# A change to a kernel

A Trainium2 kernel in raw Bass. Each change is traced through the code before it is run; then its result is given, and at the end why.

## The inputs

From the reference program:

~~~python
D_MODEL = 1024
BATCH = 1
SEQ = 512
DEPTH = 1
MIX_WIDTH = D_MODEL // 2
DN_HEADS = 4
DN_DIM = MIX_WIDTH // DN_HEADS
DN_CONV = 5
CHUNK = 64
POOL_WINDOWS = (2, 4, 8, 16)
POOL_GROUPS = 4
POOL_DIM = MIX_WIDTH // POOL_GROUPS
ML_HEADS = 4
ML_V_DIM = MIX_WIDTH // ML_HEADS
ML_QK_DIM = ML_V_DIM // 2
N_BRANCH = 3
N_EXPERTS = 32
N_GROUPS = 8
EXPERTS_PER_GROUP = N_EXPERTS // N_GROUPS
TOP_K = 2
D_EXPERT = D_MODEL // 2
MOE_BLOCK = 128
LN_EPS = 1e-5
NORM_EPS = 1e-6
SPLITS = (3 * MIX_WIDTH,
          MIX_WIDTH,
          2 * DN_HEADS,
          2 * DN_HEADS,
          MIX_WIDTH,
          ML_HEADS * ML_QK_DIM,
          ML_HEADS * ML_QK_DIM,
          MIX_WIDTH,
          MIX_WIDTH,
          2 * ML_HEADS,
          2 * ML_HEADS,
          N_BRANCH * D_MODEL)
D_IN_PROJ = sum(SPLITS)
kernel_name = 'hybrid_gdn_pool_mlstm_grouped_moe_encoder'
~~~

The reference program's inputs, by name, type and shape:

~~~text
x: float32 [1, 512, 1024]
ln_in_g: float32 [1024]
ln_in_b: float32 [1024]
w_in: float32 [1, 1024, 7200]
dn_conv_w: float32 [1, 5, 1536]
dn_a_log: float32 [1, 8]
dn_dt_bias: float32 [1, 8]
dn_norm_w: float32 [1, 512]
pool_w: float32 [1, 4, 128, 128]
pool_scale: float32 [1, 512]
ml_gate_b: float32 [1, 16]
ml_norm_w: float32 [1, 512]
w_branch: float32 [1, 3, 512, 1024]
w_out: float32 [1, 1024, 1024]
ln_mix_g: float32 [1, 1024]
ln_mix_b: float32 [1, 1024]
router_w: float32 [1024, 32]
router_b: float32 [32]
moe_w1: float32 [1, 32, 1024, 512]
moe_w3: float32 [1, 32, 1024, 512]
moe_w2: float32 [1, 32, 512, 1024]
ln_ffn_g: float32 [1, 1024]
ln_ffn_b: float32 [1, 1024]
~~~

## The kernel

This version passes the check below. Parts that the changes do not touch are left out, as marked.

~~~python
import concourse.bass as bass
from concourse import mybir
from concourse.alu_op_type import AluOpType as ALU
from contextlib import ExitStack
import numpy as np
F32 = mybir.dt.float32
F32R = mybir.dt.float32r
I32 = mybir.dt.int32
ACT = mybir.ActivationFunctionType
AX = mybir.AxisListType
P = 128
SEQ, DM = 512, 1024
NT = SEQ // P
KT = DM // P
MW = DM // 2
NH = 4
# ... lines 17 to 21 left out
NE, NG = 32, 8
EPG = NE // NG
FE = DM // 2
SLOTS = 64
WC = KT * FE
HALF = WC // 2
# ... lines 28 to 38 stand in the diff
    j = np.arange(P)[:, None]
    upto, after = (j <= i), (j >= i)
    cols = {"ident": np.eye(P), "ones": np.ones((P, P)), "before": j < i}
    cols["down"] = np.tile(np.arange(NG, 0, -1.0), (P, 1))
    cols["place"] = np.tile(np.arange(4.0), (P, 1))
    cols["count"] = np.tile(np.arange(float(SLOTS)), (P, 1))
    cols["steps"] = np.tile(SLOTS * np.arange(1.0, SEQ // SLOTS), (P, 1))
    token = np.arange(NT)[None, :, None] * P + j[:, :, None]
    row = np.stack([np.concatenate([token, 2 * token + k], axis=2) for k in range(2)], axis=1)
# ... lines 48 to 53 stand in the diff
            first_j, first_i = (j // b) % 2 == 0, (i // b) % 2 == 0
            cols[f"level{d}_{b}"] = same & (first_j & ~first_i if d == 0 else first_i & ~first_j)
    edge = np.zeros((P, 4, 16))
    for g, win in enumerate((2, 4, 8, 16)):
        half = win // 2
# ... lines 59 to 62 left out
    cols["edge"] = edge.reshape(P, 64)
    return {k: np.asarray(v, np.float32) for k, v in cols.items()}
CONST = constants()
COFF, NCONST = {}, 0
for _key, _table in CONST.items():
    COFF[_key] = (NCONST, _table.shape[1])
    NCONST += _table.shape[1]
PRODUCTS = ((0, 0), (0, 1), (1, 0))
class Chain:
    def __init__(self, eng, sem):
        self.eng, self.sem, self.n, self.base = eng, sem, 0, 0
    def add(self, ins):
        self.n += 1
        ins.then_inc(self.sem, 1)
        return ins
    def wait(self):
        self.eng.wait_ge(self.sem, self.base + self.n)
    def link(self, ins):
        self.add(ins)
        self.wait()
def bc(ap, dim, n):
    v = ap.unsqueeze(dim)
    shape = list(v.shape)
    shape[dim] = n
    return v.to_broadcast(shape)
SM_CONV, SM_NORM, SM_W, SM_BIAS, SM_RB, SM_RW = 0, 60, 72, 328, 360, 392
SM_COLS = 392 + KT * NE
def hybrid_encoder(nc, x, ln_in_g, ln_in_b, w_in, pool_w, w_branch, w_out, ln_mix_g, ln_mix_b,
                   moe_w1, moe_w3, moe_w2, ln_ffn_g, ln_ffn_b, const, small, out):
    root = ExitStack()
    stages = [[]]
    def sem(name):
        stages[-1].append(nc.alloc_semaphore(name))
        return stages[-1][-1]
# ... lines 97 to 110 left out
    h2_dram = nc.dram_tensor("h2_dram", (SEQ, DM), F32, kind="Internal").ap()
    h_dram = nc.dram_tensor("h_dram", (SEQ, DM), F32, kind="Internal").ap()
    kept_dram = nc.dram_tensor("kept_dram", (2, KT, P, SEQ), F32, kind="Internal").ap()
    y_dram = nc.dram_tensor("y_dram", (2 * SEQ, DM), F32, kind="Internal").ap()
    with root:
        def sb(stack, name, shape, dt=F32, side=None):
# ... lines 117 to 123 stand in the diff
            a, n = COFF[name]
            return cst[0:rows, a:a + n]
        ident, ones = cn("ident"), cn("ones")
        h2 = sb(root, "h2", [P, NT, DM])
        mixer = ExitStack()
# ... lines 129 to 149 left out
        front(nc, sem, sb, pb, cn, locals())
        next_stage()
        mlstm(nc, sem, sb, pb, cn, locals())
        next_stage()
        mstack.close()
        deltanet(nc, sem, sb, pb, cn, locals())
# ... lines 156 to 159 left out
        back(nc, sem, sb, pb, cn, locals())
def layer_norm_dve(dve, chain, src, stats, mv, rstd, nmr, x_ready, stats_ready, std_ready, scale_ready,
                   norm_ready, gmul_ready, g, ln_in, lag):
    for step in range(NT + lag):
# ... lines 164 to 189 left out
def front(nc, sem, sb, pb, cn, v):
    x, w_in, small, const = v["x"], v["w_in"], v["small"], v["const"]
    cst, sml, epsc, yT, qkT = (v[k] for k in ("cst", "sml", "epsc", "yT", "qkT"))
# ... lines 193 to 195 left out
    ident, ones = v["ident"], v["ones"]
    st = ExitStack()
    with st:
# ... lines 199 to 223 left out
        ident_in, const_in, small_in, ln_in = sem("ident_in"), sem("const_in"), sem("small_in"), sem("ln_in")
# ... lines 225 to 231 left out
        stats_ready, std_ready, scale_ready, norm_ready, gmul_ready, h_ready = (
            sem(f"ln1_{n}") for n in ("stats", "std", "scale", "norm", "gmul", "h"))
# ... lines 234 to 261 left out
        with nc.Block() as block:
            @block.sync
            def _(sp_):
                for t in range(NT):
                    sp_.dma_start(h[:, t, :], x[t * P:(t + 1) * P, :]).then_inc(x_in[t], 16)
                    if t == 0:
                        sp_.dma_start(lng, v["ln_in_g"].to_broadcast([P, DM])).then_inc(ln_in, 16)
                        sp_.dma_start(lnb, v["ln_in_b"].to_broadcast([P, DM])).then_inc(ln_in, 16)
                        sp_.dma_start(cst[:, 0:P], const[:, 0:P]).then_inc(ident_in, 16)
# ... lines 271 to 277 stand in the diff
                            sp_.dma_start(v["h_dram"][t * P:(t + 1) * P, :], h[:, t, :]).then_inc(h_out, 16)
                        sp_.wait_ge(h_out, 16 * NT)
                        sp_.wait_ge(turned, 2 * NT)
                    if c >= 4:
                        wait_low(sp_, c - 2)
                    sp_.dma_start(raw_room(c), w_rows[:, :, at:at + W]).then_inc(chunk_in[c % 2], 16)
            @block.tensor
            def _(pe):
                pe.wait_ge(ident_in, 16)
                for n in range(2 * NT):
                    t, half = n // 2, n % 2
                    pe.wait_ge(h_ready, t + 1)
                    for k in range(4):
                        last = pe.transpose(gate_banks[n][:, k * P:(k + 1) * P], h[:, t, 4 * half + k::KT], ident)
# ... lines 292 to 337 left out
                pe.wait_ge(const_in, 16)
# ... lines 339 to 390 left out
            def _(act):
                act.wait_ge(eps_set, 1)
                def copy_turned(t):
                    for half in range(2):
                        act.wait_ge(turned, 2 * t + half + 1)
                        act.activation(h_part[0][:, 4 * half:4 * half + 4, t * P:(t + 1) * P],
                                       gate_banks[2 * t + half][:, :].rearrange("p (k s) -> p k s", k=4), ACT.Copy).then_inc(turn_copied, 1)
                def high(c):
# ... lines 399 to 403 left out
                    act.activation(w_part[c % 2][0], raw_room(c), ACT.Copy).then_inc(w_high, 1)
# ... lines 405 to 413 left out
                act.activation(ws_part[0], sml[:, SM_W:SM_W + KT * 32].rearrange("p (k n) -> p k n", k=KT), ACT.Copy).then_inc(ws_high, 1)
                def token_gates():
                    act.wait_ge(small_proj, 1)
                    act.activation(ab[:, :, :], gps[:, 0:128].rearrange("p (t n) -> p t n", t=NT), ACT.Copy).then_inc(small_copied, 1)
# ... lines 418 to 426 left out
                def gates(n):
                    if n == 4:
                        act.wait_ge(rows_proj, 1)
                        act.activation(nrm[0:32, 0, :], rps[0][0:32, :], ACT.Copy).then_inc(rows_copied, 1)
# ... lines 431 to 433 left out
                def copy_qkv(n):
# ... lines 435 to 437 left out
                    act.activation(raw[:, n % 3, 2:2 + SEQ], pj[n % 3][:, :], ACT.Copy).then_inc(proj_copied, 1)
# ... lines 439 to 469 left out
                def root(m):
# ... lines 471 to 475 left out
                def token_copy(m):
                    act.wait_ge(tok_turned, m + 1)
                    dst = (kTok if m < 4 else vTok)[:, m % 4, :, :]
                    act.activation(dst, tp[m % 2][:, :].rearrange("p (h e) -> p h e", h=NH), ACT.Copy).then_inc(tok_copied, 1)
# ... lines 480 to 490 left out
                for n in range(20, 24):
# ... lines 492 to 495 left out
                    act.activation(up[:, 8:8 + SEQ], pj[n % 3][:, :], ACT.Copy).then_inc(proj_copied, 1)
# ... lines 497 to 516 left out
            def _(dve):
# ... lines 518 to 529 left out
                def low(c):
# ... lines 531 to 533 left out
                    dve.tensor_tensor(w_part[c % 2][1], raw_room(c), w_part[c % 2][0].bitcast(F32), ALU.subtract).then_inc(w_low_dve, 1)
                for n in range(2 * NT):
# ... lines 536 to 540 left out
                    dve.tensor_tensor(h_part[1][at], gate_banks[n][:, :].rearrange("p (k s) -> p k s", k=4),
                                      h_part[0][at].bitcast(F32), ALU.subtract).then_inc(turn_low, 1)
                low(1)
                dve.wait_ge(ws_high, 1)
                dve.tensor_tensor(ws_part[1], sml[:, SM_W:SM_W + KT * 32].rearrange("p (k n) -> p k n", k=KT),
                                  ws_part[0].bitcast(F32), ALU.subtract).then_inc(ws_low, 1)
                def gates():
# ... lines 548 to 564 left out
                    dve.tensor_tensor(gg[:, :, 8:16], sp[:, 2, :, 8:16], sp[:, 1, :, 8:16], ALU.subtract).then_inc(gates_done, 1)
# ... lines 566 to 568 left out
                    for t in range(1, NT):
                        u = NT - 1 - t
                        first = dve.tensor_tensor(others[:, t, 0:4], others[:, t - 1, 0:4], gg[:, t - 1, 8:12], ALU.add)
                        second = dve.tensor_tensor(others[:, u, 4:8], others[:, u + 1, 4:8], gg[:, u + 1, 12:16], ALU.add)
# ... lines 573 to 575 left out
                        else:
                            first.then_inc(gates_done, 1)
                            second.then_inc(gates_done, 1)
# ... lines 579 to 597 left out
                dve.tensor_tensor(acol[:, :, :], gg[:, :, 16:24], cum[:, :, 16:24], ALU.subtract).then_inc(a_done, 1)
# ... lines 599 to 622 left out
            def _(pool):
# ... lines 624 to 633 left out
                for c in POOL_LOW:
                    pool.wait_ge(proj_done, 2 * (c - 1))
                    pool.wait_ge(w_high, c + 1)
                    pool.tensor_tensor(w_part[c % 2][1], raw_room(c), w_part[c % 2][0].bitcast(F32), ALU.subtract).then_inc(w_low_pool, 1)
                chain.wait()
                edge = cn("edge").rearrange("p (g n) -> p g n", g=4)
                pool.wait_ge(const_in, 16)
                for g in range(4):
# ... lines 642 to 655 left out
                    pool.tensor_tensor(yT[:, 1, g, :], w, up[:, 8:8 + SEQ], ALU.subtract).then_inc(pooled, 1)
                    pool.wait_ge(pooled, g + 1)
def mlstm(nc, sem, sb, pb, cn, v):
    sml, epsc, yT, mq, mvx, mrow, acol, emx = (v[k] for k in ("sml", "epsc", "yT", "mq", "mvx", "mrow", "acol", "emx"))
    ident = v["ident"]
    st = ExitStack()
    with st:
# ... lines 663 to 680 left out
        with nc.Block() as block:
# ... lines 682 to 690 left out
            def _(pe):
# ... lines 692 to 698 left out
                def spread(n):
# ... lines 700 to 736 left out
            def _(act):
                def copy_scores(h):
                    if h >= 2:
                        act.wait_ge(weighted, 2 * (h - 1))
                    for j in range(NT):
                        n = 4 * h + j
                        act.wait_ge(score_done, n + 1)
                        act.activation(scores[:, h % 2, j, :], qb[n % 2][:, :], ACT.Copy).then_inc(score_copied, 1)
# ... lines 745 to 779 left out
            def _(dve):
                chain = Chain(dve, dve_chain)
                def diag(n):
# ... lines 783 to 786 left out
                    dve.scalar_tensor_tensor(mdiag[:, n % 2, :, :], mb[n % 2][:, :].rearrange("p (j i) -> p j i", j=NT), -1.0,
                                             bc(neg, 1, NT), ALU.mult, ALU.add).then_inc(diag_ready, 1)
# ... lines 789 to 828 left out
                def norm(h):
                    for t in range(NT):
                        g = h * NT + t
                        o = hs[:, t, h, :]
                        dve.tensor_scalar(o, o, mv[:, g, 0:1], rstd[:, g:g + 1], ALU.subtract, ALU.mult).then_inc(mnormed, 1)
# ... lines 834 to 839 left out
                for h in range(NH):
                    place(h)
                    if h + 2 < NH:
                        norm(h + 2)
            @block.gpsimd
            def _(pool):
                v["zero_last"](pool)
def deltanet(nc, sem, sb, pb, cn, v):
    sml, epsc, yT, qkT, kTok, vTok, beta, cum, gg = (
        v[k] for k in ("sml", "epsc", "yT", "qkT", "kTok", "vTok", "beta", "cum", "gg"))
    ident, ones = v["ident"], v["ones"]
    st = ExitStack()
    NB = 2 * NT
    BATCH = [(m % 2, m // 2 if m % 2 == 0 else NT - 1 - m // 2) for m in range(NB)]
    with st:
        def four(name, n):
# ... lines 856 to 861 stand in the diff
        gw, bw = v["gw"], v["bw"]
        w_rows, w_branch = v["w_rows"], v["w_branch"]
        h_part = v["h_part"]
        gws = sb(st, "gws", [P, 2, 2, KT, P], F32R)
# ... lines 866 to 870 left out
        pr = [pb(st, f"pr{i}") for i in range(2)]
# ... lines 872 to 874 left out
        (gr_done, kk_done, qk_done, turn_done, dif_ready, dec_ready, egr_ready, qe_ready, kk_used, mt_ready, tt_ready,
         at_ready, tn_copied) = (sem("dn_" + n) for n in (
             "gr_done", "kk_done", "qk_done", "turn_done", "dif_ready", "dec_ready", "egr_ready", "qe_ready", "kk_used",
             "mt_ready", "tt_ready", "at_ready", "tn_copied"))
        ot_ready, y1_done, y1_copied, p2_done, t_updated, again_done, again_copied = (
            sem("dn_" + n) for n in ("ot_ready", "y1_done", "y1_copied", "p2_done", "t_updated", "again_done", "again_copied"))
        ks_done, r_ready, tr_done, vn_ready, ds_done, o_done, s_updated, o_taken = (
            sem("dn_" + n) for n in ("ks_done", "r_ready", "tr_done", "vn_ready", "ds_done", "o_done", "s_updated", "o_taken"))
# ... lines 883 to 888 stand in the diff
        gw_high, gw_low = sem("dn_gw_high"), sem("dn_gw_low")
# ... lines 890 to 910 stand in the diff
        fill = []
# ... lines 912 to 920 stand in the diff
            mixed.append(op)
            seen += slot(op)
            upto = min(len(fill), int(len(fill) * seen / whole + 0.5))
            mixed += fill[given:upto]
# ... lines 925 to 933 stand in the diff
            return ap[:, :].rearrange("p (h e) -> p h e", h=NH)
        def halves(ap, l, side):
# ... lines 936 to 941 stand in the diff
            return 2 * c + r - 1
        with nc.Block() as block:
            @block.sync
            def _(sp):
                def load_gate(g):
                    c, r = g // 3, (1, 2, 0)[g % 3]
                    at = C_G + r * DM + c * P
# ... lines 949 to 981 left out
            def _(pe):
                pe.wait_ge(s_zero, 2)
                for op in order:
# ... lines 985 to 1007 left out
                        continue
                    kind, m = op[0], op[1]
                    d, t = BATCH[m]
                    tri = cn("upto" if d == 0 else "after")
# ... lines 1012 to 1017 stand in the diff
                                             start=True, stop=True)
                        last.then_inc(gr_done, 1)
                        for h in range(NH):
                            last = pe.matmul(pr[1][:, tile(h)], qkT[:, 1, h, tile(t)], qkT[:, 1, h, tile(t)],
                                             start=True, stop=True)
                        last.then_inc(kk_done, 1)
                    elif kind == "attn":
                        pe.wait_ge(dif_ready, m + 1)
                        pe.wait_ge(egr_ready, m + 1)
                        for h in range(NH):
# ... lines 1028 to 1036 stand in the diff
                    elif kind == "y1":
                        l = op[2]
                        i = at_level(m, l)
                        pe.wait_ge(ot_ready, i + 1)
# ... lines 1041 to 1047 stand in the diff
                                             halves(tn[:, m % 4, :, :], l, d)[:, h], start=True, stop=True)
                        last.then_inc(y1_done, 1)
                    elif kind == "p2":
                        l = op[2]
                        pe.wait_ge(y1_copied, at_level(m, l) + 1)
                        pe.wait_ge(y1_cleared, at_level(m, l) + 1)
                        for h in range(NH):
                            last = pe.matmul(packed(lv[d], 1, l)[:, h], y1s[:, d, h, :],
                                             halves(tt[:, m % 4, :, :], l, 1 - d)[:, h], start=True, stop=True)
                        last.then_inc(p2_done, 1)
                    elif kind == "again":
                        l = op[2]
                        pe.wait_ge(t_updated, at_level(m, l) + 1)
                        for h in range(NH):
                            last = pe.transpose(lv[d][:, tile(h)], tt[:, m % 4, h, :], ident)
# ... lines 1063 to 1071 left out
                    elif kind == "read":
# ... lines 1073 to 1078 left out
                        if m >= NB // 2 + 2:
                            pe.wait_ge(oroot_done, m - NB // 2 - 1)
# ... lines 1081 to 1084 left out
                    elif kind == "solve":
                        pe.wait_ge(r_ready, m + 1)
                        pe.wait_ge(t_updated, at_level(m, NL - 1) + 1)
# ... lines 1088 to 1104 left out
            def _(act):
                act.wait_ge(eg_arg, 1)
                act.activation(eg[:, :, :, :], eg[:, :, :, :], ACT.Exp).then_inc(eg_ready, 1)
                def high(g):
# ... lines 1109 to 1113 left out
                    act.activation(gw_part[g % 2][0], gw[g % 2], ACT.Copy).then_inc(gw_high, 1)
                high(0)
                high(1)
                for op in order:
                    if op[0] == "fill":
                        what, c, r, k = op[1:]
                        if what == "gate" and k == KT - 1:
# ... lines 1121 to 1126 left out
                            else:
# ... lines 1128 to 1130 left out
                                elif c >= 1:
# ... lines 1132 to 1135 left out
                    kind, m = op[0], op[1]
                    d, t = BATCH[m]
                    if kind == "gram":
                        act.wait_ge(gr_done, m + 1)
                        if m >= 4:
                            act.wait_ge(o_done, m - 3)
# ... lines 1142 to 1147 stand in the diff
                    elif kind == "again":
                        l = op[2]
                        act.wait_ge(again_done, at_again(m, l) + 1)
                        act.activation(halves(tn[:, m % 4, :, :], l, d), halves(heads(lv[d]), l, d), ACT.Copy).then_inc(again_copied, 1)
                    elif kind == "y1":
                        act.wait_ge(y1_done, at_level(m, op[2]) + 1)
                        act.wait_ge(y1_cleared, at_level(m, op[2]) + 1)
                        act.activation(halves(y1s[:, d, :, :], op[2], d), packed(lv[d], 0, op[2]),
                                       ACT.Copy).then_inc(y1_copied, 1)
                    elif kind == "write" and m < NB // 2:
                        act.wait_ge(o_done, m + 1)
                        act.activation(oT[:, :, tile(t)], heads(sc[m % 2]), ACT.Copy).then_inc(o_taken, 1)
                    elif kind == "norm":
                        n = m - NB // 2
# ... lines 1162 to 1164 left out
                        act.activation(mt[:, m % 4, :, :], oT[:, :, tile(t)], ACT.Square).then_inc(osq_done, 1)
# ... lines 1166 to 1171 left out
            def _(dve):
# ... lines 1173 to 1179 left out
                def low(g):
# ... lines 1181 to 1185 left out
                    dve.tensor_tensor(gw_part[g % 2][1], gw[g % 2], gw_part[g % 2][0].bitcast(F32), ALU.subtract).then_inc(gw_low, 1)
                low(0)
                low(1)
                for op in order:
# ... lines 1190 to 1208 left out
                    kind, m = op[0], op[1]
                    d, t = BATCH[m]
                    col = slice(4 * d, 4 * d + 4)
                    if kind == "gram":
# ... lines 1213 to 1216 left out
                        chain.link(dve.tensor_tensor(dd, heads(pr[0]), bc(cum[:, t, col], 2, P), ALU.subtract))
                        dve.tensor_tensor(dd, dd, bc(cn("neg_fwd" if d == 0 else "neg_bwd"), 1, NH), ALU.add).then_inc(dif_ready, 1)
                        dve.wait_ge(kk_done, m + 1)
                        dve.wait_ge(dec_ready, m + 1)
                        if m >= 4:
                            dve.wait_ge(ot_ready, at_level(m - 4, NL - 1) + 1)
                            dve.wait_ge(tr_done, m - 3)
# ... lines 1224 to 1233 stand in the diff
                            dve.wait_ge(o_done, m - 3)
                        dve.tensor_tensor(at[:, m % 4, :, :], heads(pr[0]), at[:, m % 4, :, :], ALU.mult).then_inc(at_ready, 1)
                    elif kind == "p2":
                        l = op[2]
                        dve.wait_ge(p2_done, at_level(m, l) + 1)
                        old = halves(tt[:, m % 4, :, :], l, 1 - d)
                        dve.tensor_tensor(old, old, packed(lv[d], 1, l), ALU.subtract).then_inc(t_updated, 1)
                    elif kind == "read":
# ... lines 1242 to 1244 left out
                        chain.link(dve.tensor_tensor(r, heads(sc[m % 2]), bc(eg[:, t, 0, col], 2, DV), ALU.mult))
                        dve.tensor_tensor(r, vTok[:, t, :, :], r, ALU.subtract).then_inc(r_ready, 1)
                    elif kind == "solve":
                        dve.wait_ge(tr_done, m + 1)
                        chain.link(dve.tensor_tensor(vn[:, d, :, :], heads(sc[m % 2]), bc(beta[:, t, col], 2, DV), ALU.mult))
                        if m >= 2:
                            dve.wait_ge(ds_done, m - 1)
                        dve.tensor_tensor(vnd[:, d, :, :], vn[:, d, :, :], bc(eg[:, t, 1, col], 2, DV), ALU.mult).then_inc(vn_ready, 1)
# ... lines 1253 to 1261 left out
                    elif kind == "norm":
                        r, o = tn[:, m % 4, :, :], oT[:, :, tile(t)]
                        dve.wait_ge(o_taken, m + 1)
                        dve.wait_ge(oroot_done, m - NB // 2 + 1)
                        chain.link(dve.reciprocal(r, r))
                        chain.link(dve.tensor_tensor(r, r, o, ALU.mult))
                        chain.link(dve.tensor_tensor(r, r, bc(sml[:, SM_NORM:SM_NORM + NH], 2, P), ALU.mult))
                        dve.tensor_tensor(yT[:, 0, :, tile(t)], yT[:, 0, :, tile(t)], r, ALU.mult).then_inc(y_done, 1)
            @block.gpsimd
            def _(pool):
                v["zero_last"](pool)
                for op in order:
                    if op[0] == "fill":
                        continue
                    kind, m = op[0], op[1]
                    d, t = BATCH[m]
# ... lines 1278 to 1283 stand in the diff
                        if i >= 2:
                            pool.wait_ge(p2_done, i - 1)
                        pool.memset(y1s[:, d, :, :], 0.0).then_inc(y1_cleared, 1)
                        pool.wait_ge(mt_ready, m + 1)
                        if i >= 2:
                            pool.wait_ge(y1_done, i - 1)
                        pool.tensor_tensor(ot[:, i % 2, :, :], mt[:, m % 4, :, :], bc(cn(f"level{d}_{LEVELS[l]}"), 1, NH),
# ... lines 1291 to 1299 left out
def carve(room, *sizes):
    views, at = [], 0
    for n in sizes:
        views.append(room[:, at:at + n])
        at += n
    return views
def back(nc, sem, sb, pb, cn, v):
    w_in, w_branch, w_out = v["w_in"], v["w_branch"], v["w_out"]
    cst, sml, epsc, yT, h2 = (v[k] for k in ("cst", "sml", "epsc", "yT", "h2"))
    ident, ones = v["ident"], v["ones"]
# ... lines 1310 to 1312 left out
    TE = NT * NE
    st = ExitStack()
    with st:
# ... lines 1316 to 1321 left out
        with ExitStack() as last:
            yr = sb(last, "yr", [P, NT, 2, DM])
        whi, wlo = sb(st, "whi", [P, NSPLIT, HALF], F32R), sb(st, "wlo", [P, NSPLIT, HALF], F32R)
        xg = sb(st, "xg", [SLOTS, 2, DM])
# ... lines 1326 to 1328 left out
        ys = sb(st, "ys", [SLOTS, 2, DM])
        rows_all = sb(st, "rows_all", [SLOTS, 2, NE + OVER], I32)
        flag = sb(st, "flag", [1, 1 + OVER], I32)
        gate_tok = sb(st, "gate_tok", [P, 2, NT])
        stats, mv, rstd = sb(st, "stats2", [P, NT, 2, 6]), sb(st, "mv2", [P, NT, 2]), sb(st, "rstd2", [P, NT])
        onek = sb(st, "onek", [P, 2, NT, NE])
        wo = raw[:, 8:12, :].rearrange("p (r a) (b n) -> p r (a b) n", r=2, n=512)
# ... lines 1336 to 1342 stand in the diff
            small_a, TE, TE, TE, 5 * NE, NE, 2 * NT * 2 * NE, 2 * NT * SLOTS)
        gw_col, bw_col = carve(place_one, KT * NE, KT * NE)
        lgt, pk, hi, lo, g3, gm, gts, sums, gcol, bcol, bias = carve(
            small_b, TE, 2 * TE, 2 * NT * NG, 2 * NT * NG, 3 * NT * NG, 2 * NT, 6 * NT * NG, 2 * NE, KT, KT, NE)
# ... lines 1347 to 1380 left out
        class Count:
            def __init__(self, sem, base=0):
                self.sem, self.base = sem, base
        class Signals:
            def __init__(self, first=None):
                units = len(weight_units(NE))
                self.by_name = {}
                def put(name, total):
                    self.by_name[name] = Count(sem("moe_" + name)) if first is None else Count(first.by_name[name].sem, total)
# ... lines 1390 to 1418 left out
        def wait(eng, count, value):
            if value > 0:
                eng.wait_ge(count.sem, count.base + value)
# ... lines 1422 to 1466 left out
        def tensor_program(pe, S, count, between=None):
# ... lines 1468 to 1474 left out
            def first_products(e, which, half):
# ... lines 1476 to 1484 left out
                for kk in range(4):
                    lhs = xs[:, e % 2, 4 * half + kk, :, :].rearrange("p a s -> p (a s)")
                    cols = slice(kk * FE, (kk + 1) * FE)
# ... lines 1488 to 1502 left out
            def second_products(e, half):
# ... lines 1504 to 1508 left out
                for kk in range(2):
                    k = 2 * half + kk
                    for c in range(2):
                        cols = slice(kk * DM + c * 512, kk * DM + c * 512 + 512)
# ... lines 1513 to 1533 left out
        def scalar_program(act, S, count):
            units = weight_units(count)
            def high(u):
# ... lines 1537 to 1541 left out
                act.activation(whi[:, u % NSPLIT, :], raw[:, room, :], ACT.Copy).then_inc(S.hi_done.sem, 1)
            def x_high(e):
                wait(act, S.x_turned, e + 1)
                wait(act, S.split_used, 4 * (e - 1))
                act.activation(xs[:, e % 2, :, 0, :], tx[:, :].rearrange("p (k s) -> p k s", k=KT), ACT.Copy).then_inc(S.xhi_done.sem, 1)
            def copy_h1(e):
                wait(act, S.split_used, 4 * e + 2)
                wait(act, S.h1_turned, e)
                act.activation(hc[:, 0, :], hb[0][:, :], ACT.Copy).then_inc(S.h1_copied.sem, 1)
            def copy_h3(e):
                wait(act, S.split_used, 4 * e + 4)
                wait(act, S.h3_turned, e)
                act.activation(hc[:, 1, :], hb[1][:, :], ACT.Copy).then_inc(S.h3_copied.sem, 1)
# ... lines 1555 to 1558 left out
            def take_y(e):
                wait(act, S.w2_used, 2 * e + 2)
                wait(act, S.scattered[e % 2], 16 * (e // 2))
                for c in range(2):
                    act.activation(ys[:, e % 2, c * 512:c * 512 + 512], yb[c][0:SLOTS, :], ACT.Copy).then_inc(S.y_ready.sem, 1)
# ... lines 1564 to 1581 left out
        def vector_program(dve, S, count, begun=0, between=None):
            units = weight_units(count)
            def low(u):
# ... lines 1585 to 1588 left out
                dve.tensor_tensor(wlo[:, u % NSPLIT, :], raw[:, room, :], whi[:, u % NSPLIT, :].bitcast(F32), ALU.subtract).then_inc(S.lo_done.sem, 1)
            def x_low(e):
                wait(dve, S.xhi_done, e + 1)
                dve.tensor_tensor(xs[:, e % 2, :, 1, :], tx[:, :].rearrange("p (k s) -> p k s", k=KT),
                                  xs[:, e % 2, :, 0, :].bitcast(F32), ALU.subtract).then_inc(S.xlo_done.sem, 1)
            def sum_h1(e):
                wait(dve, S.h1_turned, e + 1)
                wait(dve, S.silu_done, e)
                dve.tensor_reduce(s1[:, :, :], gb[0][:, :].rearrange("p (f a s) -> p f s a", f=FT, a=2), AX.X, ALU.add).then_inc(S.h1_summed.sem, 1)
            def product(e):
                wait(dve, S.h3_turned, e + 1)
                dve.tensor_reduce(s3[:, :, :], gb[1][:, :].rearrange("p (f a s) -> p f s a", f=FT, a=2), AX.X, ALU.add).then_inc(S.h3_summed.sem, 1)
# ... lines 1601 to 1627 left out
        with nc.Block() as block:
            @block.sync
            def _(sp):
                for row, col in ((v["ln_mix_g"], gcol), (v["ln_mix_b"], bcol)):
                    sp.dma_start(col, row.rearrange("o (p k) -> (o p) k", k=KT)).then_inc(col_in, 16)
# ... lines 1633 to 1637 left out
                sp.dma_start(lng, v["ln_mix_g"].to_broadcast([P, DM])).then_inc(ln_in, 16)
                sp.dma_start(lnb, v["ln_mix_b"].to_broadcast([P, DM])).then_inc(ln_in, 16)
# ... lines 1640 to 1650 left out
                def between(q):
                    if q == 6 * 8:
                        sp.wait_ge(over_ready, 1)
                        sp.dma_start(gf, v["ln_ffn_g"].to_broadcast([P, DM])).then_inc(lnf_in, 16)
                        sp.dma_start(bf, v["ln_ffn_b"].to_broadcast([P, DM])).then_inc(lnf_in, 16)
# ... lines 1656 to 1668 left out
            def _(pe):
# ... lines 1670 to 1690 left out
                def turn(t):
# ... lines 1692 to 1727 left out
                pe.matmul(cp[:, TE:TE + NE], ones, earlier[:, NT, :], start=True, stop=True).then_inc(pos_done, 1)
# ... lines 1729 to 1748 left out
            def _(act):
                for t in range(NT):
                    def copy_turned(half):
                        act.wait_ge(turned, 2 * t + half + 1)
                        act.activation(hT[:, 4 * half:4 * half + 4, t * P:(t + 1) * P],
                                       gp[half][:, :].rearrange("p (k s) -> p k s", k=4), ACT.Copy).then_inc(turn_copied, 1)
# ... lines 1755 to 1762 left out
                act.activation(sco, lgt, ACT.Sigmoid).then_inc(score_done, 1)
# ... lines 1764 to 1772 left out
            def _(dve):
# ... lines 1774 to 1794 left out
                dve.tensor_tensor(wc, wc, bc(cp[:, AT_SUMS:AT_SUMS + NE], 1, KT), ALU.subtract).then_inc(router_set, 1)
# ... lines 1796 to 1882 left out
                row = cn("row").rearrange("p (i c) -> p i c", c=2)
# ... lines 1884 to 1894 left out
                for k in range(2):
                    i = slice(NT * k, NT * k + NT)
                    dve.tensor_tensor(place_one[:, i, :], bc(posk[:, i], 2, SLOTS), bc(cn("count"), 1, NT), ALU.is_equal).then_inc(place_done, 1)
# ... lines 1898 to 1988 left out
def kernel(**inputs):
# ... lines 1990 to 1996 left out
    column = lambda t: _np.reshape(t, (-1, P)).T
# ... lines 1998 to 2023 left out
~~~

## The check

Each version is built for the chip and then run in the instruction-level simulator with its race detector on. The run must end, and the outputs must be finite and agree with the reference within bounds. A version can fail by a data race, a semaphore race, a deadlock, NaN or inf, wrong values, a read of memory that it has not written, or a refusal by the build. The simulator fills memory that was never written with NaN and refuses most reads of bytes that still belong to an earlier tile. The race detector takes semaphore waits and drains, with what follows from them, as order. Queue order serves between TensorE's matmuls and transposes, except in the row-tile case below; on another engine it does not order a compute instruction's write after an earlier compute instruction's read, whatever the distance. It also counts as data races, when nothing orders them, two engines on one PSUM bank and 32-partition quadrant, reads included; two matmuls from different row tiles of one tiling mode into one bank and quadrant; and two Pool instructions in which different Q7 cores both read or both write the same 16 partitions, the cores being counted from each operand's start partition. A wait on an engine's compute instruction covers its earlier compute instructions. Most reads of SBUF or PSUM bytes last written under another tensor's name are refused, padding included.

## Change 1, to the kernel above

~~~diff
--- before.py
+++ after.py
@@ -28,11 +28,13 @@
 NRAW, NSPLIT = 12, 3
 OVER = (2 * SEQ) // SLOTS
 FAR = 4096
+TE_COLS = NT * NE + 6 * NT
 NEG = -1.0e30
 OFF = np.cumsum([0, 3 * MW, MW, 2 * NH, 2 * NH, MW, NH * QK, NH * QK, MW, MW, 2 * NH, 2 * NH, 3 * DM])
 C_Q, C_K, C_V, C_Z, C_A, C_U, C_MQ, C_MV, C_MO, C_I, C_G = (
     0, MW, 2 * MW, int(OFF[1]), int(OFF[2]), int(OFF[4]), int(OFF[5]), int(OFF[7]), int(OFF[8]), int(OFF[9]), int(OFF[11]))
-LEVELS = [1, 2, 4, 8, 16, 32, 64]
+BASE = 8
+LEVELS = [8, 16, 32, 64]
 NL = len(LEVELS)
 def constants():
     i = np.arange(P)[None, :]
@@ -48,6 +50,8 @@
     cols["row"] = row.reshape(P, 2 * NT * 2) - FAR
     cols.update({"upto": upto, "after": after,
                  "neg_fwd": np.where(upto, 0.0, NEG), "neg_bwd": np.where(after, 0.0, NEG)})
+    cols["block"] = i // BASE == j // BASE
+    cols["within"] = j % BASE == np.arange(BASE)[None, :]
     for d in range(2):
         for b in LEVELS:
             same = (i // (2 * b)) == (j // (2 * b))
@@ -117,7 +121,7 @@
             return stack.enter_context(nc.sbuf_tensor(name, shape, dt, side=side))
         def pb(stack, name, shape=(P, 512), dt=F32):
             return stack.enter_context(nc.psum_tensor(name, list(shape), dt))
-        cst = sb(root, "cst", [P, NCONST])
+        cst = sb(root, "cst", [P, COFF["upto"][0] + 2 * DM + TE_COLS])
         sml = sb(root, "sml", [P, SM_COLS])
         epsc = sb(root, "epsc", [P, 4])
         def cn(name, rows=P):
@@ -271,7 +275,7 @@
                 for c, at in enumerate(starts):
                     if c == 2:
                         sp_.dma_start(sml[:, :], small).then_inc(small_in, 16)
-                        sp_.dma_start(cst[:, P:], const[:, P:]).then_inc(const_in, 16)
+                        sp_.dma_start(cst[:, P:NCONST], const[:, P:]).then_inc(const_in, 16)
                         sp_.dma_start(pw[:, :, :], v["pool_w"].rearrange("g c d -> c g d")).then_inc(pw_in, 16)
                         for t in range(NT):
                             sp_.wait_ge(h_ready, t + 1)
@@ -856,6 +860,11 @@
             return sb(st, name, [P, n, NH, P])
         mt, tt, tn, at, qe = (four(name, 4) for name in ("mt", "tt", "tn", "at", "qe"))
         ot, rhs = four("ot", 2), four("rhs", 2)
+        DIR_B, DIR_T = NH * BASE * BASE + BASE * BASE, NH * BASE + BASE
+        own, prod, inv = carve(v["cst"][:, NCONST:], 2 * NH * BASE, 2 * NH * BASE, 3 * DIR_T)
+        own, prod = (r.rearrange("p (d h j) -> p d h j", d=2, h=NH) for r in (own, prod))
+        facts = sb(st, "facts", [P, 2 * DIR_B + 4 * BASE * BASE - BASE])
+        wide = facts[:, 0:2 * NH * BASE * BASE].rearrange("p (g k j) -> p g k j", k=BASE, j=BASE)
         y1s = four("y1s", 2)
         stage = v["h2"][:, 3, :].rearrange("p (a s) -> p a s", a=2)
         sig = sb(st, "sigd", [P, SEQ])
@@ -883,6 +892,7 @@
         eg_arg, eg_ready, s_zero = sem("dn_eg_arg"), sem("dn_eg_ready"), sem("dn_s_zero")
         osq_done, osum_done, oroot_done, y_done = (sem("dn_" + n) for n in ("osq", "osum", "oroot", "y"))
         dve_chain, y1_cleared = sem("dn_dve_chain"), sem("dn_y1_cleared")
+        masked, spread, base_done, base_copied = (sem("dn_" + n) for n in ("masked", "spread", "base_done", "base_copied"))
         gw_in, bw_in = [sem(f"dn_gw_in{i}") for i in range(2)], [sem(f"dn_bw_in{i}") for i in range(2)]
         gate_done, branch_done, sig_done, gated, kept_done, next_bw = (
             sem("dn_" + n) for n in ("gate_done", "branch_done", "sig_done", "gated", "kept_done", "next_bw"))
@@ -890,21 +900,25 @@
         kept_out = [sem(f"dn_kept_out{i}") for i in range(2)]
         order = []
         for m in range(2):
-            order += [("gram", m), ("attn", m), ("turn", m)]
+            order += [("gram", m), ("attn", m)]
+        order += [("spread", 0), ("base", 0), ("solve_base", 0), ("turn", 0), ("turn", 1)]
         for p in range(NT):
             a, b = 2 * p, 2 * p + 1
-            for l in range(1, NL):
+            for l in range(NL):
                 order += [("y1", a, l), ("y1", b, l)]
-                if p >= 1 and l <= 3:
-                    order += [(("read", "solve", "write")[l - 1], m) for m in (a - 2, b - 2)]
-                if l == 4:
+                if p >= 1 and l <= 2:
+                    order += [(("read", "solve", "write")[l], m) for m in (a - 2, b - 2)]
+                if l == 3:
                     order += [("norm", m) for m in (a - 2, b - 2) if m >= NB // 2]
                 if p + 1 < NT:
-                    order += {3: [("gram", a + 2)], 4: [("attn", a + 2), ("turn", a + 2)],
-                              5: [("gram", b + 2)], 6: [("attn", b + 2), ("turn", b + 2)]}.get(l, [])
+                    order += {0: [("gram", a + 2)], 1: [("attn", a + 2), ("gram", b + 2)],
+                              2: [("attn", b + 2)], 3: [("base", p + 1)]}[l]
                 order += [("p2", a, l), ("p2", b, l)]
                 if l < NL - 1:
                     order += [("again", a, l), ("again", b, l)]
+                if p + 1 < NT:
+                    order += {2: [("spread", p + 1)],
+                              3: [("solve_base", p + 1), ("turn", a + 2), ("turn", b + 2)]}.get(l, [])
         for step in ("read", "solve", "write"):
             order += [(step, NB - 2), (step, NB - 1)]
         order += [("norm", NB - 2), ("norm", NB - 1)]
@@ -912,9 +926,9 @@
         for c in range(KT):
             for what, r, n in (("gate", 1, KT), ("branch", 1, NH), ("gate", 2, KT), ("branch", 2, NH), ("gate", 0, KT)):
                 fill += [("fill", what, c, r, k) for k in range(n)]
-        weight = {"gram": 2.2, "attn": 1.2, "turn": 1.0, "y1": 0.8, "p2": 1.0, "again": 0.7,
+        weight = {"gram": 2.2, "attn": 1.2, "turn": 1.0, "spread": 0.0, "base": 1.0, "solve_base": 3.0, "y1": 0.8, "p2": 1.0, "again": 0.7,
                   "read": 0.5, "solve": 0.5, "write": 0.2, "norm": 3.0}
-        slot = lambda op: weight[op[0]] if op[1] % 2 == 1 or op[0] in ("gram", "attn", "turn", "norm") else 0.0
+        slot = lambda op: weight[op[0]] if op[1] % 2 == 1 or op[0] not in ("y1", "p2", "again", "read", "solve", "write") else 0.0
         whole = sum(slot(op) for op in order)
         mixed, given, seen = [], 0, 0.0
         for op in order:
@@ -925,9 +939,9 @@
             given = upto
         order = mixed
         def at_level(m, l):
-            return (m // 2) * 2 * (NL - 1) + 2 * (l - 1) + m % 2
+            return (m // 2) * 2 * NL + 2 * l + m % 2
         def at_again(m, l):
-            return (m // 2) * 2 * (NL - 2) + 2 * (l - 1) + m % 2
+            return (m // 2) * 2 * (NL - 1) + 2 * l + m % 2
         def tile(t):
             return slice(t * P, (t + 1) * P)
         def heads(ap):
@@ -936,6 +950,10 @@
             return ap.rearrange("p h (n s b) -> p h n s b", s=2, b=LEVELS[l])[:, :, :, side, :]
         def packed(bank, part, l):
             return bank[:, 256 * part:256 * part + 256].rearrange("p (h n b) -> p h n b", h=NH, b=LEVELS[l])
+        def dirs(flat, first, second, n, q):
+            step = second - first
+            return flat[:, first:first + 2 * step].rearrange("p (d x) -> p d x", d=2)[:, :, 0:NH * q]\
+                .rearrange("p d (h x) -> p d h x", h=NH)[:, :, :, 0:n]
         def fill_gate(c, r):
             return 3 * c + (1, 2, 0).index(r)
         def fill_branch(c, r):
@@ -1012,6 +1030,8 @@
                     if kind == "gram":
                         if m >= 1:
                             pe.wait_ge(at_ready, m)
+                            pe.wait_ge(kk_used, m)
+                        if m % 2 == 0 and m >= 2:
                             pe.wait_ge(tn_copied, m)
                         for h in range(NH):
                             last = pe.matmul(pr[0][:, tile(h)], gg[:, t, 4 * d + h:4 * d + h + 1].to_broadcast([P, P]), tri,
@@ -1028,9 +1048,14 @@
                             last = pe.matmul(pr[0][:, tile(h)], qkT[:, 1, h, tile(t)], qkT[:, 0, h, tile(t)],
                                              start=True, stop=True)
                         last.then_inc(qk_done, 1)
+                    elif kind == "base":
+                        pe.wait_ge(spread, m + 1)
+                        pe.matmul(pr[1][:, :], cn("block"), facts[:, 0:2 * NH * BASE * BASE],
+                                  start=True, stop=True).then_inc(base_done, 1)
                     elif kind == "turn":
-                        pe.wait_ge(kk_used, m + 1)
                         pe.wait_ge(tt_ready, m + 1)
+                        if m % 2 == 1:
+                            pe.wait_ge(tn_copied, m)
                         for h in range(NH):
                             last = pe.transpose(pr[1][:, tile(h)], tt[:, m % 4, h, :], ident)
                         last.then_inc(turn_done, 1)
@@ -1041,7 +1066,7 @@
                         pe.wait_ge(tn_copied, m + 1)
                         if i >= 2:
                             pe.wait_ge(t_updated, i - 1)
-                        if l > 1:
+                        if l > 0:
                             pe.wait_ge(again_copied, at_again(m, l - 1) + 1)
                         for h in range(NH):
                             last = pe.matmul(packed(lv[d], 0, l)[:, h], ot[:, i % 2, h, :],
@@ -1142,6 +1167,12 @@
                         act.activation(qe[:, m % 4, :, :], heads(pr[0]), ACT.Exp).then_inc(egr_ready, 1)
                         act.wait_ge(dif_ready, m + 1)
                         act.activation(at[:, m % 4, :, :], at[:, m % 4, :, :], ACT.Exp).then_inc(dec_ready, 1)
+                    elif kind == "base":
+                        act.wait_ge(base_done, m + 1)
+                        if m >= 1:
+                            act.wait_ge(tt_ready, 2 * m)
+                        act.activation(facts[:, 0:2 * DIR_B].rearrange("p (d x) -> p d x", d=2)[:, :, 0:NH * BASE * BASE],
+                                       pr[1][:, :].rearrange("p (d x) -> p d x", d=2), ACT.Copy).then_inc(base_copied, 1)
                     elif kind == "turn":
                         act.wait_ge(turn_done, m + 1)
                         act.activation(tn[:, m % 4, :, :], heads(pr[1]), ACT.Copy).then_inc(tn_copied, 1)
@@ -1224,10 +1255,31 @@
                         dve.tensor_tensor(mt[:, m % 4, :, :], heads(pr[1]), dd, ALU.mult).then_inc(kk_used, 1)
                         dve.wait_ge(kk_used, m + 1)
                         dve.tensor_tensor(mt[:, m % 4, :, :], mt[:, m % 4, :, :], bc(beta[:, t, col], 2, P), ALU.mult).then_inc(mt_ready, 1)
-                        dve.wait_ge(mt_ready, m + 1)
-                        chain.link(dve.scalar_tensor_tensor(tt[:, m % 4, :, :], mt[:, m % 4, :, :], -1.0,
-                                                            bc(cn(f"level{d}_1"), 1, NH), ALU.mult, ALU.mult))
-                        dve.tensor_tensor(tt[:, m % 4, :, :], tt[:, m % 4, :, :], bc(ident, 1, NH), ALU.add).then_inc(tt_ready, 1)
+                    elif kind == "spread":
+                        for i in range(2):
+                            n = 2 * m + i
+                            dve.wait_ge(masked, n + 1)
+                            chain.add(dve.tensor_reduce(own[:, i, :, :], tt[:, n % 4, :, :].rearrange("p h (b j) -> p h j b", j=BASE),
+                                                        AX.X, ALU.add))
+                        chain.wait()
+                        dve.tensor_tensor(wide, bc(own[:, :, :, :].rearrange("p d h j -> p (d h) j"), 2, BASE),
+                                          bc(bc(cn("within"), 1, 2 * NH), 3, BASE), ALU.mult).then_inc(spread, 1)
+                        chain.link(dve.tensor_copy(inv[:, 0:2 * DIR_T].rearrange("p (d x) -> p d x", d=2)[:, :, 0:NH * BASE]
+                                                   .rearrange("p d (h j) -> p d h j", h=NH), bc(bc(cn("within"), 1, 2), 2, NH)))
+                    elif kind == "solve_base":
+                        dve.wait_ge(base_copied, m + 1)
+                        for s in range(BASE - 1):
+                            k, n = BASE - 1 - s, BASE - 1 - s
+                            column = dirs(inv, k, DIR_T + s, 1, BASE)
+                            rest = dirs(inv, 0, DIR_T + s + 1, n, BASE)
+                            row = dirs(facts, k * BASE, DIR_B + s * BASE + s + 1, n, BASE * BASE)
+                            chain.link(dve.tensor_tensor(prod[:, :, :, 0:n], column.to_broadcast([P, 2, NH, n]), row, ALU.mult))
+                            chain.link(dve.tensor_tensor(rest, rest, prod[:, :, :, 0:n], ALU.subtract))
+                        for i in range(2):
+                            n = 2 * m + i
+                            dve.tensor_tensor(tt[:, n % 4, :, :].rearrange("p h (b j) -> p h b j", j=BASE),
+                                              bc(inv[:, i * DIR_T:i * DIR_T + NH * BASE].rearrange("p (h j) -> p h j", h=NH), 2, P // BASE),
+                                              bc(cn("block").rearrange("p (b j) -> p b j", j=BASE), 1, NH), ALU.mult).then_inc(tt_ready, 1)
                     elif kind == "attn":
                         dve.wait_ge(qk_done, m + 1)
                         if m >= 4:
@@ -1278,6 +1330,9 @@
                     if kind == "gram":
                         pool.wait_ge(egr_ready, m + 1)
                         pool.tensor_tensor(qe[:, m % 4, :, :], qe[:, m % 4, :, :], qkT[:, 0, :, tile(t)], ALU.mult).then_inc(qe_ready, 1)
+                    elif kind == "attn":
+                        pool.wait_ge(mt_ready, m + 1)
+                        pool.tensor_tensor(tt[:, m % 4, :, :], mt[:, m % 4, :, :], bc(cn("block"), 1, NH), ALU.mult).then_inc(masked, 1)
                     elif kind == "y1":
                         l = op[2]
                         i = at_level(m, l)
@@ -1336,7 +1391,7 @@
         merged = raw[:, 6:8, :].rearrange("p a (b n) -> p (a b) n", n=SEQ)
         free_at = COFF["upto"][0]
         lng, lnb = cst[:, free_at:free_at + DM], cst[:, free_at + DM:free_at + 2 * DM]
-        sco, posk, sk = carve(cst[:, free_at + 2 * DM:], TE, 2 * NT, 4 * NT)
+        sco, posk, sk = carve(cst[:, free_at + 2 * DM:free_at + 2 * DM + TE_COLS], TE, 2 * NT, 4 * NT)
         sco, sk = sco.rearrange("p (t e) -> p t e", t=NT), sk.rearrange("p (a t) -> p a t", a=4)
         gf, bf, scratch = lng, lnb, cst[:, free_at:free_at + 2 * DM]
         sel, rank, mask, earlier, m23, table, place_one = carve(
~~~

### Trace

1. Hunks in order.
 - Constants: `LEVELS` becomes [8,16,32,64], so NL = 4; `TE_COLS` = 128+24 = 152; tables `block` (128 columns) and `within` (8) are added.
 - `cst` is resized, and its DMA stops at `NCONST`.
 - deltanet: `own`, `prod` and `inv` are carved from the tail of `cst`; `facts` is new in SBUF; semaphores `masked`, `spread`, `base_done` and `base_copied` are new.
 - `order`, `weight`, `slot`, `at_level` and `at_again` are rewritten; `dirs` is added.
 - PE: gram and turn waits change, `base` writes pr[1], and y1 uses l > 0.
 - ACT: `base` copies pr[1] to `facts`.
 - DVE: `spread` and `solve_base` replace the old `tt` seed.
 - Pool: `attn` writes `tt`.
 - back: the last carve of `cst` is bounded.

2. `cst` sizes. Before `upto` stand 128·3+8+4+64+7+16 = 483 columns. The tensor is 483+2048+152 = 2683. `NCONST` = 483+512+136+1024+64 = 2219. The tail holds 464 columns; `own`+`prod`+`inv` = 64+64+120 = 248. It fits, and back's carve ends exactly at 2683. `facts` adds 888·4 = 3552 B and `cst` loses 168·4 = 672 B. The full SBUF total rests on omitted lines and cannot be formed.

3. Does `dirs` stay in bounds? For `facts`, first = 8(7-s) and second = 320+9s+1, so step = 265+17s. At s=0 the step is 265 ≥ 256 and the slice ends at 586; at s=3 the step is 316 and the end 664; at s=6 the step is 367 and the end 742 ≤ 888. For `inv`, the column step is 33+2s ≥ 32 with end 73+3s ≤ 91; the rest step is 41+s with end 82+2s ≤ 94 ≤ 120. All legal. The elements actually addressed lie inside written ranges: h·64 plus at most 63 within each direction.

4. Is bank pr[1] shared safely? `base` waits `spread`, which needs `masked`, which needs `mt_ready`, so the gram reads by DVE are over. `turn` waits `tt_ready`, which follows `base_copied`. An odd turn waits `tn_copied >= m`, and an even gram with m >= 2 waits `tn_copied >= m`. An odd gram follows its predecessor through `kk_used`. These close the bank.

5. Is `facts` ordered? `wide` is written by DVE, read by PE, then overwritten by ACT after `base_done`. ACT also waits `tt_ready >= 2*m`, and DVE's own reads are chained. Closed.

6. Does the new `order` still satisfy the unchanged waits? With p=1, a=2, b=3 the list at l=0 is y1(2,0), y1(3,0), read 0, read 1, gram 4, p2(2,0), p2(3,0), again(2,0), again(3,0). At l=1 it is y1(2,1), y1(3,1), solve 0, solve 1, attn 4, gram 5, p2(2,1), p2(3,1), and so on. At l=2 come write 0 and write 1. In the old list read, solve and write stood at l = 1, 2, 3, and gram a+2 came at l=3 after the writes. Now gram 4 precedes solve 0 and write 0.

7. The ACT wait in gram: `if m >= 4: act.wait_ge(o_done, m - 3)`. For m=4 it needs `o_done` >= 1. The count goes per batch, as `kind == "write"` uses `act.wait_ge(o_done, m + 1)`. Pair p=0 emits no read, solve or write, so the count is 0 when ACT reaches gram 4. The increment itself is in omitted PE lines, but the output of batch 0 cannot precede its solve or write.

8. The DVE wait in gram: `dve.wait_ge(tr_done, m - 3)`, so `tr_done` >= 1 for m=4. DVE's solve branch waits `tr_done, m + 1` before reading `sc[m % 2]`, and PE's solve branch waits `r_ready`; so `tr_done` 1 belongs to PE's solve 0. The increment line is left out, yet DVE's use of it fixes its place.

9. Can PE reach solve 0 while DVE stands in gram 4?
 - PE issues gram 4, then p2(2,0), whose `y1_copied` came from ACT's y1 before gram.
 - PE then meets again(2,0): `pe.wait_ge(t_updated, at_level(m, l) + 1)`, with at_level(2,0) = 8, so 9.
 - That increment is DVE's p2(2,0): `dve.tensor_tensor(old, old, packed(lv[d], 1, l), ALU.subtract).then_inc(t_updated, 1)`.
 - DVE's p2(2,0) stands after gram 4 in the same `order`, and DVE is waiting there for `tr_done`.
 - PE's solve 0 stands after again(2,0).
 So DVE waits on PE's solve 0, PE waits on DVE's p2(2,0), and neither can advance. Fills only insert further operations; they do not reorder these.

10. ACT gives a second cycle. ACT in gram 4 waits for `o_done`; PE's write 0 at l=2 follows p2(2,1), which waits `y1_copied` of l=1, an ACT operation after gram 4. Even an early `tr_done` would leave this one. DVE also waits `dec_ready` in gram 4, which ACT issues only after its own wait. The first pair is unaffected: m = 0..3 skip the `m >= 4` waits.

11. First pair, p=0: spread 0, base 0, solve_base 0, turn 0, turn 1 stand after both attn. `masked` reaches 2 from Pool's attn 0 and 1, `tt_ready` reaches 2, and the turns follow. It advances, so the stop is in p=1.

12. Is the substitution itself right? For d=0 the mask is `neg_fwd`, kept where partition j <= column i, so `mt` is upper triangular. `facts` holds M[k, j] by row. `dirs` gives direction 0 the first argument: `row` at `k * BASE`, columns 0..k-1, with k = 7-s. Those are lower entries, zero after Exp of -1e30. Direction 1 takes columns s+1.., zero likewise. `inv` would stay the identity, and the in-block correction would be lost. That points to wrong values, but only if the run ended.

13. Weighing: the wait cycle in p=1 holds on every schedule and stops the run before any output. The swapped triangles would show only afterwards. No printed line supports an earlier race, and the space total is the remaining uncertainty. The forecast is a deadlock at gram 4.

Verdict before the run: it deadlocks (chance of passing: 3 in 100).

### Result

The version deadlocked.

~~~text
DeadlockException: Deadlock detected!
simulate(): machine quiescent with 25 timeline(s) still parked — deadlock:
  core 0 I-2471: parked on SemWait { wait: SyncWait { sync_type: semaphore, id: 226, ant_name: Some("dn_sig_done"), wait_mode: sem_ge_imm, wait_value: Some(9), wait_reg: None }, receive_overhead_ns: 0 }
  core 0 I-3086: parked on SemWait { wait: SyncWait { sync_type: semaphore, id: 196, ant_name: Some("dn_t_updated"), wait_mode: sem_ge_imm, wait_value: Some(9), wait_reg: None }, receive_overhead_ns: 29 }
  core 0 I-4356: parked on SemWait { wait: SyncWait { sync_type: semaphore, id: 204, ant_name: Some("dn_o_done"), wait_mode: sem_ge_imm, wait_value: Some(1), wait_reg: None }, receive_overhead_ns: 8 }
[cut]
~~~

## Trying a fix

Steps 7 to 10 found it: the parked waits `dn_o_done` for 1 and `dn_t_updated` for 9 are ACT's gram 4 and PE's again(2,0). The fix puts solve and write before that gram. Step 12's exchanged triangles would follow, and need exchanged `dirs` arguments. The message is cut.

~~~diff
--- before.py
+++ after.py
@@ -907,6 +907,6 @@
             for l in range(NL):
                 order += [("y1", a, l), ("y1", b, l)]
-                if p >= 1 and l <= 2:
-                    order += [(("read", "solve", "write")[l], m) for m in (a - 2, b - 2)]
+                if p >= 1 and l == 0:
+                    order += [(step, m) for step in ("read", "solve", "write") for m in (a - 2, b - 2)]
                 if l == 3:
                     order += [("norm", m) for m in (a - 2, b - 2) if m >= NB // 2]
@@ -1271,7 +1271,7 @@
                         for s in range(BASE - 1):
                             k, n = BASE - 1 - s, BASE - 1 - s
-                            column = dirs(inv, k, DIR_T + s, 1, BASE)
-                            rest = dirs(inv, 0, DIR_T + s + 1, n, BASE)
-                            row = dirs(facts, k * BASE, DIR_B + s * BASE + s + 1, n, BASE * BASE)
+                            column = dirs(inv, s, DIR_T + k, 1, BASE)
+                            rest = dirs(inv, s + 1, DIR_T, n, BASE)
+                            row = dirs(facts, s * BASE + s + 1, DIR_B + k * BASE, n, BASE * BASE)
                             chain.link(dve.tensor_tensor(prod[:, :, :, 0:n], column.to_broadcast([P, 2, NH, n]), row, ALU.mult))
                             chain.link(dve.tensor_tensor(rest, rest, prod[:, :, :, 0:n], ALU.subtract))
~~~

Solve and write 0 and 1 now stand before gram 4, as they already stand back to back for the last pair. The exchanged views walk upper rows for direction 0 and lower rows for direction 1. Their slices end by 751 of 888 and 94 of 120, with steps of at least 273 and 33, so they fit. The risks are left-out waits around read, solve and write, and races that the deadlock hid. A pass is more likely than not. Chance of passing: 80 in 100.

The patched version passed the check.

The run confirms that the two hunks together pass; the patched version was not run on a chip. No run tested either hunk alone, so the triangle hunk rests on the code. The patch cures the fault. It gives up the spread of `read`, `solve` and `write` over three levels: for p >= 1 all six operations stand before `p2` at l=0.

## Why change 1 failed

The deciding rule is in the code: each engine walks `order` in sequence, so the operation that frees a slot must not depend on anything that the engine waiting for the slot has after that wait. Here `write` 0 stood behind again(2,0) on PE, which needs DVE's p2(2,0), and DVE's gram 4 ahead of it needs the `dec_ready` that ACT gives only after its wait for `write` 0. Before the change `write` stood before `gram` at l=3. The second rule is that elimination must walk the triangle that the mask keeps. The Trainium skill's page on debugging hangs names unsatisfiable semaphore waits as a cause, so a chip would hang too.

The trace in hindsight. Steps 7 and 10 decided it.

Step 9 is false in "DVE is waiting there for `tr_done`": the printed code waits for `o_done` >= 1 and `dec_ready` >= 5 before that, and ACT, parked on `o_done`, leaves `dec_ready` at 4. The `tr_done` cycle was a further obstacle, not the one met.

Steps 7 and 8 inferred increments from left-out lines; the message confirms that `o_done` had not reached 1. The run got past the build, so the space doubt of step 2 is closed.

Step 12's swapped triangles were never run on their own. The patched version exchanges the two directions' offsets in `dirs`, and its pass agrees with step 12 without proving it.

To carry over. When a change reorders one operation list that several engines walk, take each wait for a reused slot and follow what its increment needs across the engines. An increment whose operation stands later in the list is harmless if that chain ends. It deadlocks if the chain comes back to something that the waiting engine has after its wait.
